# A change to a kernel

A Trainium2 kernel in Tile. Each change is traced through the code before it is run; then its result is given, and at the end why.

## The reference

~~~python
import jax, jax.numpy as jnp
from jax import lax
import numpy as np
D_MODEL = 1024
BATCH = 1
SEQ = 2048
DEPTH = 1
N_HEADS = 8
HEAD_DIM = 64
N_KV_HEADS = 2
GQA_GROUP = N_HEADS // N_KV_HEADS
ATTN_WIDTH = N_HEADS * HEAD_DIM
WINDOW = 128
BLOCK = 128
CONV_WIDTH = D_MODEL - ATTN_WIDTH
CONV_GROUPS = 8
CONV_K = 3
MIX_WIDTH = ATTN_WIDTH + CONV_WIDTH
KV_WIDTH = N_KV_HEADS * HEAD_DIM
IN_COLS = ATTN_WIDTH + 2 * KV_WIDTH + 3 * CONV_WIDTH
D_FF = 4 * D_MODEL
EPS = 1e-6
NEG_INF = -1e30
kernel_name = "hymba_swa_sink_shortconv_relu2"
def rms_norm(x, g):
    xf = x.astype(jnp.float32)
    y = xf * lax.rsqrt(jnp.mean(xf * xf, axis=-1, keepdims=True) + EPS)
    return (y * g.astype(jnp.float32)).astype(x.dtype)
def swa_sink_attention(q, k, v, sinks):
    b, s = q.shape[0], q.shape[1]
    nb = s // BLOCK
    qb = q.reshape(b, nb, BLOCK, N_KV_HEADS, GQA_GROUP, HEAD_DIM)
    pad = ((0, 0), (BLOCK, 0), (0, 0), (0, 0))
    kp = jnp.pad(k, pad).reshape(b, nb + 1, BLOCK, N_KV_HEADS, HEAD_DIM)
    vp = jnp.pad(v, pad).reshape(b, nb + 1, BLOCK, N_KV_HEADS, HEAD_DIM)
    kw = jnp.concatenate([kp[:, :-1], kp[:, 1:]], axis=2)
    vw = jnp.concatenate([vp[:, :-1], vp[:, 1:]], axis=2)
    scale = HEAD_DIM ** -0.5
    sc = jnp.einsum('bnqhgd,bnkhd->bnhgqk', qb, kw).astype(jnp.float32) * scale
    blk = jnp.arange(nb)[:, None] * BLOCK
    qpos = blk + jnp.arange(BLOCK)[None, :]
    kpos = blk - BLOCK + jnp.arange(2 * BLOCK)[None, :]
    delta = qpos[:, :, None] - kpos[:, None, :]
    mask = (delta >= 0) & (delta < WINDOW) & (kpos[:, None, :] >= 0)
    sc = jnp.where(mask[None, :, None, None], sc, NEG_INF)
    sink = jnp.broadcast_to(sinks.astype(jnp.float32).reshape(1, 1, N_KV_HEADS, GQA_GROUP, 1, 1),
                            sc.shape[:-1] + (1,))
    p = jax.nn.softmax(jnp.concatenate([sc, sink], axis=-1), axis=-1)[..., :-1]
    o = jnp.einsum('bnhgqk,bnkhd->bnqhgd', p.astype(v.dtype), vw)
    return o.reshape(b, s, ATTN_WIDTH)
def short_conv(u, w):
    s = u.shape[1]
    up = jnp.pad(u, ((0, 0), (CONV_K - 1, 0), (0, 0)))
    out = w[0] * up[:, 0:s]
    for i in range(1, CONV_K):
        out = out + w[i] * up[:, i:i + s]
    return out
def setup_inputs(seed: int = 0) -> dict:
    key = jax.random.key(seed)
    ks = jax.random.split(key, 14)
    f32 = jnp.float32
    def nrm(k, shape, scale):
        return jax.random.normal(k, shape, f32) * scale
    return {
        "x": nrm(ks[0], (BATCH, SEQ, D_MODEL), 1.0),
        "attn_norm_g": 1.0 + nrm(ks[1], (DEPTH, D_MODEL), 0.02),
        "w_in": nrm(ks[2], (DEPTH, D_MODEL, IN_COLS), D_MODEL ** -0.5),
        "q_norm_g": 1.0 + nrm(ks[3], (DEPTH, HEAD_DIM), 0.02),
        "k_norm_g": 1.0 + nrm(ks[4], (DEPTH, HEAD_DIM), 0.02),
        "sinks": nrm(ks[5], (DEPTH, N_HEADS), 0.5),
        "conv_w": nrm(ks[6], (DEPTH, CONV_K, CONV_WIDTH), CONV_K ** -0.5),
        "attn_out_g": 1.0 + nrm(ks[7], (DEPTH, ATTN_WIDTH), 0.02),
        "conv_out_g": 1.0 + nrm(ks[8], (DEPTH, CONV_WIDTH), 0.02),
        "w_out": nrm(ks[9], (DEPTH, MIX_WIDTH, D_MODEL), MIX_WIDTH ** -0.5),
        "mlp_norm_g": 1.0 + nrm(ks[10], (DEPTH, D_MODEL), 0.02),
        "w_up": nrm(ks[11], (DEPTH, D_MODEL, D_FF), D_MODEL ** -0.5),
        "w_down": nrm(ks[12], (DEPTH, D_FF, D_MODEL), D_FF ** -0.5),
    }
def reference(x, attn_norm_g, w_in, q_norm_g, k_norm_g, sinks, conv_w,
              attn_out_g, conv_out_g, w_out, mlp_norm_g, w_up, w_down):
    b, s, _ = x.shape
    for l in range(DEPTH):
        h = rms_norm(x, attn_norm_g[l])
        z = h @ w_in[l]
        o0 = ATTN_WIDTH
        o1 = o0 + KV_WIDTH
        o2 = o1 + KV_WIDTH
        o3 = o2 + CONV_WIDTH
        o4 = o3 + CONV_WIDTH
        q = z[..., :o0].reshape(b, s, N_HEADS, HEAD_DIM)
        k = z[..., o0:o1].reshape(b, s, N_KV_HEADS, HEAD_DIM)
        v = z[..., o1:o2].reshape(b, s, N_KV_HEADS, HEAD_DIM)
        gate_b = z[..., o2:o3]
        gate_c = z[..., o3:o4]
        xc = z[..., o4:]
        q = rms_norm(q, q_norm_g[l])
        k = rms_norm(k, k_norm_g[l])
        y_attn = swa_sink_attention(q, k, v, sinks[l])
        y_conv = gate_b * short_conv(gate_c * xc, conv_w[l])
        y = jnp.concatenate([rms_norm(y_attn, attn_out_g[l]),
                             rms_norm(y_conv, conv_out_g[l])], axis=-1)
        x = x + y @ w_out[l]
        hm = rms_norm(x, mlp_norm_g[l])
        x = x + jnp.square(jax.nn.relu(hm @ w_up[l])) @ w_down[l]
    return x
_drawn_inputs = setup_inputs
def setup_inputs(seed=0):
    import zlib
    import numpy as np
    out = dict(_drawn_inputs(seed))
    spreads = {}
    factors = {'q_norm_g': 4.636,
     'k_norm_g': 5.784,
     'sinks': 64.0,
     'attn_out_g': 75.3,
     'conv_out_g': 77.999,
     'mlp_norm_g': 14.421}
    for name, (base, spread) in spreads.items():
        noise = np.random.default_rng([zlib.crc32(name.encode()), seed]).standard_normal(out[name].shape)
        drawn = base * np.exp(spread * noise) if base else spread * noise
        out[name] = __import__('jax').numpy.asarray(drawn.astype(out[name].dtype))
    for name, factor in factors.items():
        out[name] = (out[name] * factor).astype(out[name].dtype)
    return out
~~~

## The kernel

This version passes the check below. Lines that stand in the diff are not repeated here, as marked.

~~~python
from contextlib import ExitStack
import concourse.bass as bass
import concourse.tile as tile
from concourse import mybir
from concourse._compat import with_exitstack
# ... lines 6 to 11 stand in the diff
P = 128
D = 1024
S = 2048
KD = D // P
HEADS, KVH, DH = 8, 2, 64
GQ = HEADS // KVH
AW = HEADS * DH
CW = D - AW
NCT = CW // P
DFF = 4 * D
EPS = 1e-6
NEG = -1e30
O_K = AW
O_V = O_K + KVH * DH
O_B = O_V + KVH * DH
O_C = O_B + CW
O_X = O_C + CW
CH = 512
NT = CH // P
NCHUNK = S // CH
# ... lines 32 to 37 stand in the diff
    tc: tile.TileContext,
    x: bass.AP,
    attn_norm_g: bass.AP,
    w_in: bass.AP,
    q_norm_g: bass.AP,
    k_norm_g: bass.AP,
    sinks: bass.AP,
    conv_w: bass.AP,
    attn_out_g: bass.AP,
    conv_out_g: bass.AP,
    w_out: bass.AP,
    mlp_norm_g: bass.AP,
    w_up: bass.AP,
    w_down: bass.AP,
    out: bass.AP,
):
    nc = tc.nc
    xf = x[0]
    of = out[0]
    wi, wo, wu, wd = w_in[0], w_out[0], w_up[0], w_down[0]
# ... lines 58 to 64 stand in the diff
        return psum.tile([P, 512], F32, tag=tag, name=name, bufs=BANKS[tag])
    def row(tag, name, bufs, dt=F32):
        return pool.tile([P, D], dt, tag=tag, name=name, bufs=bufs)
    mhalf = const.tile([P, 16], F32, name="mhalf")
    nc.gpsimd.memset(mhalf, -0.5)
    ident = const.tile([P, P], F32, name="ident")
    nc.gpsimd.memset(ident, 1.0)
    nc.gpsimd.affine_select(
        ident, ident, pattern=[[-1, P]], compare_op=ALU.is_equal, fill=0.0, base=0, channel_multiplier=1
    )
    def rsqrt_mean(dst, src, n, width, name):
        ms = pool.tile([P, width], F32, tag=f"ms{width}", name=f"ms_{name}", bufs=2)
        nc.vector.tensor_scalar(ms, src, 1.0 / n, EPS, op0=ALU.mult, op1=ALU.add)
        nc.gpsimd.tensor_tensor(dst, ms, mhalf[:, :width], op=ALU.pow)
    def weights(src_list, name, gains=None):
        raw = pool.tile([P, 2048], F32, tag="raw", name=f"raw_{name}", bufs=2)
        for dst, src in src_list(raw):
            nc.sync.dma_start(dst, src)
        hl = pool.tile([P, 2, 2048], F32R, tag="whl", name=f"w_{name}", bufs=2)
        if gains is None:
            nc.scalar.copy(hl[:, 0, :], raw)
            nc.vector.tensor_tensor(hl[:, 1, :], raw, hl[:, 0, :].bitcast(F32), op=ALU.subtract)
        else:
            w = 2048 // len(gains)
            for i, g in enumerate(gains):
                r = slice(i * w, (i + 1) * w)
                nc.scalar.activation(hl[:, 0, r], raw[:, r], AF.Copy, scale=g)
                nc.vector.scalar_tensor_tensor(
                    hl[:, 1, r], raw[:, r], g, hl[:, 0, r].bitcast(F32), op0=ALU.mult, op1=ALU.subtract
                )
        return hl
    def cols256(w, c0):
        def src(raw):
            return [(raw.rearrange("p (k c) -> p k c", k=KD), w[:, c0 : c0 + 256].rearrange("(k p) c -> p k c", p=P))]
        return src
    def mm3(ps, st, mv, first, last):
        nc.tensor.matmul(ps, st(0), mv(0), start=first, stop=False)
        nc.tensor.matmul(ps, st(0), mv(1), start=False, stop=False)
        nc.tensor.matmul(ps, st(1), mv(0), start=False, stop=last)
    def norm_transpose(src, gb, dst, t, name):
        xt = row("xt", f"xt_{name}", 2)
        nc.sync.dma_start(xt, src)
        junk = pool.tile([P, CH + 2], F32, tag="s2", name=f"junk_{name}", bufs=4).bitcast(BF16)[:, :D]
        ss = pool.tile([P, 1], F32, tag="ss", name=f"ss_{name}", bufs=2)
        nc.scalar.activation(junk, xt, AF.Square, accum_out=ss)
        rs = pool.tile([P, 1], F32, tag="rs", name=f"rs_{name}", bufs=2)
        rsqrt_mean(rs, ss, D, 1, name)
        nc.vector.scalar_tensor_tensor(xt, xt, rs, gb, op0=ALU.mult, op1=ALU.mult)
        for kk in range(0, KD, 4):
            pt = bank("tr", f"pt_{name}_{kk}")
            for j in range(4):
                nc.tensor.transpose(pt[:, j * P : (j + 1) * P], xt[:, (kk + j) * P : (kk + j + 1) * P], ident)
            p3 = pt.rearrange("p (k t) -> p k t", k=4)
            dh = dst[0][:, kk : kk + 4, t * P : (t + 1) * P]
            dl = dst[1][:, kk : kk + 4, t * P : (t + 1) * P]
            nc.scalar.copy(dh, p3)
            nc.vector.tensor_tensor(dl, p3, dh.bitcast(F32), op=ALU.subtract)
    def gain_row(g, name):
# ... lines 123 to 145 stand in the diff
    nc.scalar.dma_start(g_qk[:, 0, :], q_norm_g[0].partition_broadcast(P))
    nc.scalar.dma_start(g_qk[:, 1, :], k_norm_g[0].partition_broadcast(P))
    nc.gpsimd.tensor_scalar(g_qk[:, 0, :], g_qk[:, 0, :], DH**-0.5, None, op0=ALU.mult)
    sink = const.tile([P, HEADS], F32, name="sink")
    nc.scalar.dma_start(sink, sinks[0].partition_broadcast(P))
    nsink = const.tile([P, HEADS], F32, name="nsink")
    nc.gpsimd.tensor_scalar(nsink, sink, -1.0, None, op0=ALU.mult)
    cw = const.tile([P, NCT, 3], F32, name="cw")
    for t in range(3):
        nc.scalar.dma_start(cw[:, :, t], conv_w[0][t].rearrange("(i p) -> p i", p=P))
    g_y = const.tile([P, 2, NCT], F32, name="g_y")
    for kv in range(KVH):
        nc.scalar.dma_start(
            g_y[kv * DH : (kv + 1) * DH, 0, :],
            attn_out_g[0][kv * GQ * DH : (kv + 1) * GQ * DH].rearrange("(i d) -> d i", d=DH),
        )
# ... lines 162 to 172 stand in the diff
                hl = weights(cols256(wi, pc * 256), f"qkv{c}_{pc}")
                w4 = hl.rearrange("p s (k c) -> p s k c", k=KD)
                for t in range(NT):
                    ps = bank("mm", f"pz{c}_{pc}_{t}")[:, :256]
                    for k in range(KD):
                        mm3(
                            ps,
                            lambda s, k=k, t=t: h[s][:, k, t * P : (t + 1) * P],
                            lambda s, k=k: w4[:, s, k, :],
                            k == 0,
                            k == KD - 1,
# ... lines 184 to 303 stand in the diff
                        lambda s, k=k: w4[:, s, k, i * P : (i + 1) * P],
                        lambda s, k=k: h[s][:, k, :],
# ... lines 306 to 324 stand in the diff
                nc.gpsimd.tensor_copy(halo[:, ct, :], u[:, CH : CH + 2])
                y = pool.tile([P, CH + 2], F32, tag="s2", name=f"y_{nm}_{i}", bufs=4)[:, :CH]
                nc.vector.tensor_scalar(y, u[:, :CH], cw[:, ct, 0:1], None, op0=ALU.mult)
                for tap in (1, 2):
                    nc.vector.scalar_tensor_tensor(
# ... lines 330 to 339 stand in the diff
                yt.append(yh)
                nc.scalar.copy(yh[:, 0], y)
                nc.gpsimd.tensor_tensor(yh[:, 1], y, yh[:, 0].bitcast(F32), op=ALU.subtract)
                if ct == 0:
                    nc.scalar.activation(ssc, y, AF.Square)
# ... lines 345 to 414 stand in the diff
        ps = bank("at", f"pu_{nm}")
        for k in range(KD):
            mm3(
                ps,
                lambda s, k=k: w4[:, s, k, ft * P : (ft + 1) * P],
                lambda s, k=k: hm[c][s][:, k, :],
                k == 0,
                k == KD - 1,
            )
        f = pool.tile([P, 2, CH], F32R, tag="ff", name=f"ff_{nm}", bufs=NFF)
        rl = pool.tile([P, CH + 2], F32, tag="s2", name=f"rl_{nm}", bufs=4)[:, :CH]
        nc.scalar.activation(rl, ps, AF.Relu)
        nc.gpsimd.tensor_tensor(rl, rl, rl, op=ALU.mult)
        nc.scalar.copy(f[:, 0], rl)
        nc.vector.tensor_tensor(f[:, 1], rl, f[:, 0].bitcast(F32), op=ALU.subtract)
        ff[2 * u + ft, c] = f
    NTT = TOK // P
# ... lines 432 to 439 stand in the diff
            r = half * TOK + t * P
            a = row("acc", f"acc{half}_{t}", 8)
            nc.sync.dma_start(a, x1_dram[r : r + P, :])
            acc.append(a)
        for fb in range(NB):
            nm = f"{half}_{fb}"
            ff = {}
            if fb == 0:
                pieces = [weights(cols256(wu, fb * FB + u * 256), f"wu_{nm}_{u}") for u in range(2)]
                for c in range(2):
                    for u in range(2):
                        for ft in range(2):
                            up(pieces[u], nm, u, ft, c, hm, ff)
            else:
                for u in range(2):
                    hl = weights(cols256(wu, fb * FB + u * 256), f"wu_{nm}_{u}")
                    for c in range(2):
                        for ft in range(2):
                            up(hl, nm, u, ft, c, hm, ff)
            if fb == NB - 1 and half + 1 < NHALF:
                hm = prepare_half(half + 1)
            for dh in range(2):
                cs = slice(dh * 512, (dh + 1) * 512)
                def src(raw, fb=fb, cs=cs):
                    return [
                        (
                            raw.rearrange("p (j c) -> p j c", j=NJ),
                            wd[fb * FB : (fb + 1) * FB, cs].rearrange("(j p) c -> p j c", p=P),
                        )
                    ]
                hl = weights(src, f"wd_{nm}_{dh}")
                w4 = hl.rearrange("p s (j c) -> p s j c", j=NJ)
                for t in range(NTT):
                    c, q = divmod(t, NT)
                    ps = bank("mm", f"pd_{nm}_{t}_{dh}")
                    for j in range(NJ):
                        mm3(
                            ps,
                            lambda s, j=j: ff[j, c][:, s, q * P : (q + 1) * P],
                            lambda s, j=j: w4[:, s, j, :],
                            j == 0,
                            j == NJ - 1,
                        )
                    nc.vector.tensor_tensor(acc[t][:, cs], ps, acc[t][:, cs], op=ALU.add)
                    if fb == NB - 1:
                        r = half * TOK + t * P
                        nc.sync.dma_start(of[r : r + P, cs], acc[t][:, cs])
_INS = ['x', 'attn_norm_g', 'w_in', 'q_norm_g', 'k_norm_g', 'sinks', 'conv_w', 'attn_out_g', 'conv_out_g', 'w_out', 'mlp_norm_g', 'w_up', 'w_down']
_OUTS = [((1, 2048, 1024), 'float32')]
def kernel(**inputs):
    import numpy as _np
    import concourse.bacc as _bacc
    import concourse.tile as _tile
    from concourse import mybir as _mybir
    from concourse.bass_utils import run_bass_kernel_spmd as _run
    nc = _bacc.Bacc("TRN2", target_bir_lowering=False, num_devices=1)
    arrays, args = {}, []
    for name in _INS:
        a = _np.ascontiguousarray(inputs[name])
        arrays[f"in_{name}_dram"] = a
        args.append(nc.dram_tensor(f"in_{name}_dram", a.shape, _mybir.dt.from_np(a.dtype), kind="ExternalInput").ap())
    for i, (shape, dtype) in enumerate(_OUTS):
        dt = _mybir.dt.from_np(_np.dtype(dtype))
        args.append(nc.dram_tensor(f"out_{i}_dram", shape, dt, kind="ExternalOutput").ap())
    with _tile.TileContext(nc) as tc:
        hymba_layer(tc, *args)
    r = _run(nc, [arrays], core_ids=[0])
    got = tuple(r.results[0][f"out_{i}_dram"] for i in range(len(_OUTS)))
    return got[0]
~~~

## The check

Each version is built for the chip and then run in the instruction-level simulator with its race detector on. The run must end, and the outputs must be finite and agree with the reference within bounds. A version can fail by a data race, a semaphore race, a deadlock, NaN or inf, wrong values, a read of memory that it has not written, or a refusal by the build. The simulator fills memory that was never written with NaN and refuses most reads of bytes that still belong to an earlier tile. Tile gives a tile its slot at its first write; tiles of one tag take their slots in the order in which the code first writes them, while other ready work may be reordered; a deadlock over slots is found when the kernel is built.

## Change 1, to the kernel above

~~~diff
--- before.py
+++ after.py
@@ -6,6 +6,7 @@
 F32 = mybir.dt.float32
 F32R = mybir.dt.float32r
 BF16 = mybir.dt.bfloat16
+I32 = mybir.dt.int32
 AF = mybir.ActivationFunctionType
 ALU = mybir.AluOpType
 AX = mybir.AxisListType
@@ -32,6 +33,7 @@
 TOK = 1024
 FB = 512
 NFF = 9
+F0, F1, F2, F3, FA, FB_ = 14,2,10,10,7,1
 @with_exitstack
 def hymba_layer(
     ctx: ExitStack,
@@ -58,7 +60,7 @@
     const = ctx.enter_context(tc.tile_pool(name="const", bufs=1))
     pool = ctx.enter_context(tc.tile_pool(name="work", bufs=1))
     psum = ctx.enter_context(tc.tile_pool(name="psum", bufs=1, space=bass.MemoryType.PSUM))
-    BANKS = {"mm": 3, "at": 3, "po": 1, "tr": 1}
+    BANKS = {"mm": 3, "at": 4, "tr": 1}
     dram = ctx.enter_context(tc.tile_pool(name="dram", bufs=1, space=bass.MemoryType.DRAM))
     x1_dram = dram.tile([S, D], F32, name="x1_dram")
     def bank(tag, name):
@@ -123,23 +125,24 @@
         gb = row("gb", name, 1)
         nc.scalar.dma_start(gb, g[0].partition_broadcast(P))
         return gb
-    def prepare(src, r0, gb, pool_, tag, name):
-        dst = [pool_.tile([P, KD, CH], F32R, tag=f"{tag}{s}", name=f"{tag}{s}_{name}", bufs=1) for s in range(2)]
+    def parts(pool_, tag, name):
+        return [pool_.tile([P, KD, CH], F32R, tag=f"{tag}{s}", name=f"{tag}{s}_{name}", bufs=1) for s in range(2)]
+    def prepare(src, r0, gb, dst, name):
         for t in range(NT):
             r = r0 + t * P
             norm_transpose(src[r : r + P, :], gb, dst, t, f"{name}_{t}")
-        return dst
+            yield
     g_attn = gain_row(attn_norm_g, "g_attn")
-    h = prepare(xf, 0, g_attn, pool, "h", "a0")
-    mask = const.tile([P, 3, P], F32, name="mask")
-    nc.gpsimd.memset(mask, 0.0)
-    for i in (0, 2):
-        nc.gpsimd.affine_select(
-            mask[:, i, :], mask[:, i, :], pattern=[[1, P]], compare_op=ALU.is_gt, fill=NEG, base=0, channel_multiplier=-1
-        )
+    h = parts(pool, "h", "a0")
+    for _ in prepare(xf, 0, g_attn, h, "a0"):
+        pass
+    later = const.tile([P, P], I32, name="later")
+    nc.gpsimd.memset(later, 1)
     nc.gpsimd.affine_select(
-        mask[:, 1, :], mask[:, 1, :], pattern=[[-1, P]], compare_op=ALU.is_ge, fill=NEG, base=0, channel_multiplier=1
+        later, later, pattern=[[1, P]], compare_op=ALU.is_gt, fill=0.0, base=0, channel_multiplier=-1
     )
+    neg = const.tile([P, 1], F32, name="neg")
+    nc.gpsimd.memset(neg, NEG)
     ones = const.tile([P, 1], F32, name="ones")
     nc.gpsimd.memset(ones, 1.0)
     g_qk = const.tile([P, 2, DH], F32, name="g_qk")
@@ -162,11 +165,12 @@
     nc.scalar.dma_start(g_y[:, 1, :], conv_out_g[0].rearrange("(i p) -> p i", p=P))
     halo = const.tile([P, NCT, 2], F32, name="halo")
     nc.gpsimd.memset(halo, 0.0)
+    g_mlp = None
     with tc.tile_pool(name="mix", bufs=1) as mix:
-        kw = mix.tile([P, 4, 2, P], F32R, name="kw")
-        vz = mix.tile([P, 2, 2, 4, DH], F32R, name="vz")
-        for i in range(2):
-            nc.gpsimd.memset(vz[:, i, :, 1:3, :].bitcast(F32), 0.0)
+        kw = mix.tile([P, 2, KVH, 2, P], F32R, name="kw")
+        vz = mix.tile([P, 2, KVH, 2, 2, DH], F32R, name="vz")
+        for kv in range(KVH):
+            nc.gpsimd.memset(vz[:, :, kv, 1, 1 - kv, :].bitcast(F32), 0.0)
         def project_qkv(c, h):
             z = [row("acc", f"z{c}_{t}", 8) for t in range(NT)]
             for pc in range(3):
@@ -184,120 +188,147 @@
                         )
                     nc.scalar.copy(z[t][:, pc * 256 : (pc + 1) * 256], ps)
             return z
-        def attention(b, zt, t, ra):
+        nh = HEADS + KVH
+        def qk_norm(b, zt):
             nm = f"b{b}"
-            nh = HEADS + KVH
             own = b % 2
             zqk = zt[:, : nh * DH].rearrange("p (h d) -> p h d", h=nh)
-            st = mix.tile([P, nh + KVH, 2 * DH], F32R, tag="st", name=f"st_{nm}", bufs=1)
-            stf = st.bitcast(F32)
-            sq = stf[:, :nh, DH:]
-            nc.gpsimd.tensor_tensor(sq, zqk, zqk, op=ALU.mult)
+            sq = mix.tile([P, nh, DH], F32, tag="sq", name=f"sq_{nm}", bufs=1)
+            nc.scalar.activation(sq, zqk, AF.Square)
             ssq = mix.tile([P, nh], F32, tag="ssq", name=f"ssq_{nm}", bufs=2)
             nc.vector.tensor_reduce(ssq, sq, axis=AX.X, op=ALU.add)
             rq = mix.tile([P, nh], F32, tag="rq", name=f"rq_{nm}", bufs=2)
             rsqrt_mean(rq, ssq, DH, nh, nm)
             nc.vector.tensor_tensor(zqk, zqk, rq[:, :, None].to_broadcast([P, nh, DH]), op=ALU.mult)
             for i, (h0, h1) in enumerate(((0, HEADS), (HEADS, nh))):
-                nc.gpsimd.tensor_tensor(
+                nc.vector.tensor_tensor(
                     zqk[:, h0:h1], zqk[:, h0:h1], g_qk[:, i, None, :].to_broadcast([P, h1 - h0, DH]), op=ALU.mult
                 )
-            nc.scalar.copy(st[:, :nh, :DH], zqk)
-            nc.vector.tensor_tensor(st[:, :nh, DH:], zqk, stf[:, :nh, :DH], op=ALU.subtract)
-            nc.gpsimd.tensor_copy(st[:, nh:, :DH], stf[:, HEADS:nh, DH:])
-            nc.gpsimd.tensor_copy(st[:, nh:, DH:], stf[:, HEADS:nh, :DH])
-            zv = zt[:, O_V:O_B].rearrange("p (h d) -> p h d", h=KVH)
-            nc.scalar.copy(vz[:, own, 0, 0:4:3, :], zv)
-            nc.vector.tensor_tensor(
-                vz[:, own, 1, 0:4:3, :], zv, vz[:, own, 0, 0:4:3, :].bitcast(F32), op=ALU.subtract
-            )
-            qt = mix.tile([P, HEADS, P], F32R, tag="qt", name=f"qt_{nm}", bufs=1)
-            for hb in range(2):
-                pt = bank("at", f"ptq_{nm}_{hb}")
-                for j in range(4):
-                    nc.tensor.transpose(pt[:, j * P : (j + 1) * P], stf[:, hb * 4 + j, :], ident)
-                nc.scalar.copy(qt[:, hb * 4 : hb * 4 + 4, :].rearrange("p h q -> p (h q)"), pt)
-            pt = bank("at", f"ptk_{nm}")
+            for kv in range(KVH):
+                zv = zt[:, O_V + kv * DH : O_V + (kv + 1) * DH]
+                vh = vz[:, own, kv, :, kv, :]
+                nc.scalar.copy(vh, zv[:, None, :].to_broadcast([P, 2, DH]))
+                nc.vector.tensor_tensor(vz[:, own, kv, 0, 1 - kv, :], zv, vh[:, 0, :].bitcast(F32), op=ALU.subtract)
+        def qk_transpose(b, zt):
+            nm = f"b{b}"
+            own = b % 2
+            lo, hi = slice(0, DH), slice(DH, P)
+            qt = mix.tile([P, HEADS // 2, 2, P], F32R, tag="qt", name=f"qt_{nm}", bufs=1)
+            pt = bank("at", f"ptq_{nm}")
             for j in range(4):
-                nc.tensor.transpose(pt[:, j * P : (j + 1) * P], stf[:, HEADS + j, :], ident)
-            nc.scalar.copy(kw[:, :, own, :], pt.rearrange("p (j k) -> p j k", j=4))
-            blocks = (0, 1) if b else (0,)
-            nk = len(blocks) * P
-            mk = mask[:, 1 - own : 3 - own, :].rearrange("p b k -> p (b k)")[:, :nk]
-            sc = mix.tile([P, HEADS, 2 * P], F32, tag="sc", name=f"sc_{nm}", bufs=1)
+                nc.tensor.transpose(pt[:, j * P : (j + 1) * P], zt[:, j * P : (j + 1) * P], ident)
+            pk = bank("at", f"ptk_{nm}")[:, :P]
+            nc.tensor.transpose(pk, zt[:, O_K:O_V], ident)
+            p3 = pt.rearrange("p (j q) -> p j q", j=4)
+            for i, (a, o) in enumerate(((lo, hi), (hi, lo))):
+                nc.scalar.copy(qt[a, :, i, :], p3[a])
+                nc.vector.tensor_tensor(qt[o, :, i, :], p3[a], qt[a, :, i, :].bitcast(F32), op=ALU.subtract)
+                nc.scalar.copy(kw[a, i, i, own, :], pk[a])
+                nc.scalar.copy(kw[o, 1 - i, i, own, :], pk[a])
+                nc.vector.tensor_tensor(kw[o, i, i, own, :], pk[a], kw[a, i, i, own, :].bitcast(F32), op=ALU.subtract)
+                nc.vector.tensor_tensor(
+                    kw[a, 1 - i, i, own, :], pk[a], kw[a, i, i, own, :].bitcast(F32), op=ALU.subtract
+                )
+            return qt
+        def softmax(b, qt):
+            nm = f"b{b}"
+            nk = (2 if b else 1) * P
+            own = b % 2
+            sc = mix.tile([P, HEADS, P], F32, tag="sc", name=f"sc_{nm}", bufs=1)
             for pr in range(HEADS // 2):
                 kv = pr * 2 // GQ
-                ps = bank("at", f"psc_{nm}_{pr}").rearrange("p (h k) -> p h k", h=2)
+                ps = bank("at", f"psc_{nm}_{pr}").rearrange("p (h s k) -> p h s k", h=2, s=2)
                 for j in range(2):
                     for r in range(2):
                         nc.tensor.matmul(
-                            ps[:, j, :nk],
-                            qt[:, pr * 2 + j, :],
-                            kw[:, 2 * r + kv, :, :].rearrange("p b k -> p (b k)")[:, :nk],
+                            ps[:, j].rearrange("p s k -> p (s k)")[:, :nk],
+                            qt[:, pr, j, :],
+                            kw[:, r, kv, :, :].rearrange("p s k -> p (s k)")[:, :nk],
                             start=r == 0,
                             stop=r == 1,
                         )
-                nc.vector.tensor_tensor(
-                    sc[:, pr * 2 : pr * 2 + 2, :nk],
-                    ps[:, :, :nk],
-                    mk[:, None, :].to_broadcast([P, 2, nk]),
-                    op=ALU.add,
-                )
+                s2 = sc[:, pr * 2 : pr * 2 + 2, :]
+                nc.scalar.copy(s2, ps[:, :, own, :])
+                for j in range(2):
+                    other = ps[:, j, 1 - own, :] if b else neg.to_broadcast([P, P])
+                    nc.vector.copy_predicated(s2[:, j, :], later, other)
             ngm = mix.tile([P, HEADS], F32, tag="ngm", name=f"ngm_{nm}", bufs=2)
-            nc.vector.tensor_reduce(ngm, sc[:, :, :nk], axis=AX.X, op=ALU.max, negate=True)
+            nc.vector.tensor_reduce(ngm, sc, axis=AX.X, op=ALU.max, negate=True)
             nc.vector.tensor_tensor(ngm, ngm, nsink, op=ALU.min)
             den = mix.tile([P, HEADS], F32, tag="den", name=f"den_{nm}", bufs=2)
             for hd in range(HEADS):
                 nc.scalar.activation(
-                    sc[:, hd, :nk],
-                    sc[:, hd, :nk],
-                    AF.Exp,
-                    bias=ngm[:, hd : hd + 1],
-                    accum_out=den[:, hd : hd + 1],
+                    sc[:, hd, :], sc[:, hd, :], AF.Exp, bias=ngm[:, hd : hd + 1], accum_out=den[:, hd : hd + 1]
                 )
             es = mix.tile([P, HEADS], F32, tag="es", name=f"es_{nm}", bufs=2)
             nc.vector.tensor_tensor(es, sink, ngm, op=ALU.add)
             nc.scalar.activation(es, es, AF.Exp)
             nc.vector.tensor_tensor(den, den, es, op=ALU.add)
             nc.vector.reciprocal(den, den)
-            for hd in range(HEADS):
-                nc.vector.tensor_scalar(sc[:, hd, :nk], sc[:, hd, :nk], den[:, hd : hd + 1], None, op0=ALU.mult)
-            po = bank("po", f"po_{nm}")
-            n_mm = 2 * len(blocks) * 3
-            i_mm = 0
+            nc.vector.tensor_tensor(sc, sc, den[:, :, None].to_broadcast([P, HEADS, P]), op=ALU.mult)
+            return sc
+        def values(b, sc, fill):
+            nm = f"b{b}"
+            own = b % 2
+            def transposed(kv):
+                pt = bank("at", f"ptp_{nm}_{kv}")
+                for j in range(GQ):
+                    nc.tensor.transpose(pt[:, j * P : (j + 1) * P], sc[:, kv * GQ + j, :], ident)
+                pp = [
+                    mix.tile([P, 2, 512], F32R, tag="pp", name=f"pp_{nm}_{kv}_{i}", bufs=4)
+                    for i in range(2 if b else 1)
+                ]
+                p0 = pp[0]
+                nc.scalar.copy(p0[:, 0, :], pt)
+                nc.vector.tensor_tensor(p0[:, 1, :], pt, p0[:, 0, :].bitcast(F32), op=ALU.subtract)
+                if b:
+                    for i in range(2):
+                        full, part = (p[:, i, :].rearrange("p (j q) -> p j q", j=GQ) for p in pp)
+                        nc.gpsimd.affine_select(
+                            part,
+                            full,
+                            pattern=[[0, GQ], [1, P]],
+                            compare_op=ALU.is_ge,
+                            fill=0.0,
+                            base=0,
+                            channel_multiplier=-1,
+                        )
+                        nc.vector.tensor_tensor(full, full.bitcast(F32), part.bitcast(F32), op=ALU.subtract)
+                    return [(1 - own, pp[0]), (own, pp[1])]
+                return [(own, pp[0])]
+            pps = [transposed(kv) for kv in range(KVH)]
+            fill(FA)
+            po = []
             for kv in range(KVH):
-                for kb in blocks:
-                    pt = bank("at", f"ptp_{nm}_{kv}_{kb}")
-                    for j in range(GQ):
-                        nc.tensor.transpose(
-                            pt[:, j * P : (j + 1) * P], sc[:, kv * GQ + j, kb * P : (kb + 1) * P], ident
-                        )
-                    pp = mix.tile([P, 2, 512], F32R, tag="pp", name=f"pp_{nm}_{kv}_{kb}", bufs=2)
-                    nc.scalar.copy(pp[:, 0, :], pt)
-                    nc.vector.tensor_tensor(pp[:, 1, :], pt, pp[:, 0, :].bitcast(F32), op=ALU.subtract)
-                    v = vz[:, kb].rearrange("p s (v c) d -> p s v (c d)", v=KVH)
-                    for sv, sp in ((0, 0), (0, 1), (1, 0)):
-                        nc.tensor.matmul(
-                            po, v[:, sv, kv, :], pp[:, sp, :], start=i_mm == 0, stop=i_mm == n_mm - 1
-                        )
-                        i_mm += 1
+                ps = bank("at", f"po_{nm}_{kv}")
+                po.append(ps)
+                n_mm = 2 * len(pps[kv])
+                for i, (part, slot, pp) in enumerate([(pa, sl, p) for sl, p in pps[kv] for pa in range(2)]):
+                    v = vz[:, slot, kv, part].rearrange("p c d -> p (c d)")
+                    nc.tensor.matmul(ps, v, pp[:, part, :], start=i == 0, stop=i == n_mm - 1)
+                if not kv:
+                    fill(FB_)
+            o = pool.tile([P, CH + 2], F32, tag="s2", name=f"o_{nm}", bufs=4)[:, :CH]
+            for kv in range(KVH):
+                a, z_ = (slice(kv * DH, (kv + 1) * DH), slice((1 - kv) * DH, (2 - kv) * DH))
+                nc.scalar.copy(o[a], po[kv][z_])
+                nc.vector.tensor_tensor(o[a], po[kv][a], o[a], op=ALU.add)
             at = pool.tile([P, 2, NCT, P], F32R, tag="ff", name=f"at_{nm}", bufs=NFF)
-            po3 = po.rearrange("p (i q) -> p i q", i=NCT)
-            nc.scalar.copy(at[:, 0], po3)
-            nc.vector.tensor_tensor(at[:, 1], po3, at[:, 0].bitcast(F32), op=ALU.subtract)
-            sqa = sc[:, :2, :].rearrange("p h (a q) -> p (h a) q", a=2)
-            nc.scalar.activation(sqa, po3, AF.Square)
-            ssa = sc[:, 2, :P]
-            nc.vector.tensor_reduce(ssa, sqa.rearrange("p i q -> p q i"), axis=AX.X, op=ALU.add)
-            pa = bank("tr", f"pa_{nm}")
-            nc.tensor.matmul(pa[:, :1], ssa, ones, start=True, stop=True)
-            rsqrt_mean(ra[:, t : t + 1], pa[:, :1], AW, 1, nm + "o")
-            return at
+            ah, al = (at[:, i].rearrange("p i q -> p (i q)") for i in range(2))
+            nc.scalar.copy(ah, o)
+            nc.vector.tensor_tensor(al, o, ah.bitcast(F32), op=ALU.subtract)
+            nc.scalar.activation(o, o, AF.Square)
+            nc.vector.tensor_tensor(o[:, : 2 * P], o[:, : 2 * P], o[:, 2 * P :], op=ALU.add)
+            nc.vector.tensor_tensor(o[:, :P], o[:, :P], o[:, P : 2 * P], op=ALU.add)
+            return at, o
+        def attn_rstd(b, sqa, dst):
+            pa = bank("tr", f"pa_b{b}")
+            nc.tensor.matmul(pa[:, :1], sqa[:, :P], ones, start=True, stop=True)
+            rsqrt_mean(dst, pa[:, :1], AW, 1, f"b{b}o")
         def conv_pair(c, h, j, yt, ssc):
             nm = f"c{c}_{j}"
-            def group(hl, i, what):
+            def group(hl, ps, i):
                 w4 = hl.rearrange("p s (k c) -> p s k c", k=KD)
-                ps = bank("mm", f"p{what}_{nm}_{i}")
                 for k in range(KD):
                     mm3(
                         ps,
@@ -306,19 +337,23 @@
                         k == 0,
                         k == KD - 1,
                     )
-                return ps
+                    if k < KD - 1:
+                        yield
             hl = weights(cols256(wi, O_C + j * 256), f"wc_{nm}")
             gc = []
             for i in range(2):
-                ps = group(hl, i, "c")
+                ps = bank("mm", f"pc_{nm}_{i}")
+                yield from group(hl, ps, i)
                 g = pool.tile([P, CH + 2], F32, tag="s2", name=f"u_{nm}_{i}", bufs=4)
                 nc.scalar.copy(g[:, 2:], ps)
                 gc.append(g)
+                yield
             hl = weights(cols256(wi, O_X + j * 256), f"wx_{nm}")
             conv = []
             for i in range(2):
                 ct = 2 * j + i
-                ps = group(hl, i, "x")
+                ps = bank("mm", f"px_{nm}_{i}")
+                yield from group(hl, ps, i)
                 u = gc[i]
                 nc.gpsimd.tensor_copy(u[:, :2], halo[:, ct, :])
                 nc.vector.tensor_tensor(u[:, 2:], ps, u[:, 2:], op=ALU.mult)
@@ -330,10 +365,12 @@
                         y, u[:, tap : tap + CH], cw[:, ct, tap : tap + 1], y, op0=ALU.mult, op1=ALU.add
                     )
                 conv.append(y)
+                yield
             hl = weights(cols256(wi, O_B + j * 256), f"wb_{nm}")
             for i in range(2):
                 ct = 2 * j + i
-                ps = group(hl, i, "b")
+                ps = bank("mm", f"pb_{nm}_{i}")
+                yield from group(hl, ps, i)
                 y = conv[i]
                 nc.vector.tensor_tensor(y, ps, y, op=ALU.mult)
                 yh = pool.tile([P, 2, CH], F32R, tag="ff", name=f"yt_{nm}_{i}", bufs=NFF)
@@ -345,70 +382,106 @@
                 else:
                     nc.scalar.activation(y, y, AF.Square)
                     nc.gpsimd.tensor_tensor(ssc, ssc, y, op=ALU.add)
-        def out_projection(c, at, yt, ra, rc):
-            x1 = []
+                yield
+        def out_projection(c, part, ys, rs, x1):
+            for dh in range(2):
+                cs = slice(dh * 512, (dh + 1) * 512)
+                def src(raw, cs=cs):
+                    r3 = raw.rearrange("p (i c) -> p i c", i=NCT)
+                    if part:
+                        return [(r3, wo[AW:, cs].rearrange("(i p) c -> p i c", p=P))]
+                    return [
+                        (
+                            r3[kv * DH : (kv + 1) * DH],
+                            wo[kv * GQ * DH : (kv + 1) * GQ * DH, cs].rearrange("(i d) c -> d i c", d=DH),
+                        )
+                        for kv in range(KVH)
+                    ]
+                gains = [g_y[:, part, i : i + 1] for i in range(NCT)]
+                hl = weights(src, f"wo{c}_{part}_{dh}", gains)
+                w4 = hl.rearrange("p s (i c) -> p s i c", i=NCT)
+                for t in range(NT):
+                    ps = bank("mm", f"pout{c}_{part}_{dh}_{t}")
+                    for i in range(NCT):
+                        def y(s, i=i, t=t):
+                            return ys[i][:, s, t * P : (t + 1) * P] if part else ys[t][:, s, i, :]
+                        mm3(ps, y, lambda s, i=i: w4[:, s, i, :], i == 0, i == NCT - 1)
+                        if i < NCT - 1:
+                            yield
+                    nc.vector.scalar_tensor_tensor(
+                        x1[t][:, cs], ps, rs[:, t : t + 1], x1[t][:, cs], op0=ALU.mult, op1=ALU.add
+                    )
+                    if dh and not part:
+                        r = (c * NT + t) * P
+                        nc.sync.dma_start(x1_dram[r : r + P, :], x1[t])
+                    yield
+        def besides(c, h, yt, rc, x1, nxt):
+            ssc = mix.tile([P, CH], F32, tag="ssc", name=f"ssc{c}", bufs=1)
+            for j in range(2):
+                yield from conv_pair(c, h, j, yt, ssc)
             for t in range(NT):
                 r = (c * NT + t) * P
                 xr = row("acc", f"x1_{c}_{t}", 8)
                 nc.sync.dma_start(xr, xf[r : r + P, :])
                 x1.append(xr)
-            for dh in range(2):
-                cs = slice(dh * 512, (dh + 1) * 512)
-                for part in range(2):
-                    def src(raw, part=part, cs=cs):
-                        r3 = raw.rearrange("p (i c) -> p i c", i=NCT)
-                        if part:
-                            return [(r3, wo[AW:, cs].rearrange("(i p) c -> p i c", p=P))]
-                        return [
-                            (
-                                r3[kv * DH : (kv + 1) * DH],
-                                wo[kv * GQ * DH : (kv + 1) * GQ * DH, cs].rearrange("(i d) c -> d i c", d=DH),
-                            )
-                            for kv in range(KVH)
-                        ]
-                    gains = [g_y[:, part, i : i + 1] for i in range(NCT)]
-                    hl = weights(src, f"wo{c}_{part}_{dh}", gains)
-                    w4 = hl.rearrange("p s (i c) -> p s i c", i=NCT)
+            out = out_projection(c, 1, yt, rc, x1)
+            nxt = nxt()
+            for i, _ in enumerate(nxt):
+                if i == 0:
+                    pc = bank("tr", f"pc{c}")
                     for t in range(NT):
-                        ps = bank("mm", f"pout{c}_{part}_{dh}_{t}")
-                        for i in range(NCT):
-                            def y(s, i=i, t=t):
-                                return yt[i][:, s, t * P : (t + 1) * P] if part else at[t][:, s, i, :]
-                            mm3(ps, y, lambda s, i=i: w4[:, s, i, :], i == 0, i == NCT - 1)
-                        rs = (ra, rc)[part]
-                        nc.vector.scalar_tensor_tensor(
-                            x1[t][:, cs], ps, rs[:, t : t + 1], x1[t][:, cs], op0=ALU.mult, op1=ALU.add
-                        )
-                        if part and dh:
-                            r = (c * NT + t) * P
-                            nc.sync.dma_start(x1_dram[r : r + P, :], x1[t])
-        def mixers(c, h):
+                        nc.tensor.matmul(pc[:, t : t + 1], ssc[:, t * P : (t + 1) * P], ones, start=True, stop=True)
+                    rsqrt_mean(rc, pc[:, :NT], CW, NT, f"rc{c}")
+                yield
+                for _ in range(4):
+                    next(out)
+                    yield
+            yield from out
+        def mixers(c, h, nxt):
             z = project_qkv(c, h)
-            at, yt = [], []
+            at, yt, x1 = [], [], []
             ra = pool.tile([P, NT], F32, tag="ra", name=f"ra{c}", bufs=2)
             rc = pool.tile([P, NT], F32, tag="rc", name=f"rc{c}", bufs=2)
-            ssc = mix.tile([P, CH], F32, tag="ssc", name=f"ssc{c}", bufs=1)
+            steps = besides(c, h, yt, rc, x1, nxt)
+            def fill(n):
+                for _ in range(n):
+                    next(steps, None)
+            qk_norm(c * NT, z[0])
+            fill(F0)
+            sqa = None
             for t in range(NT):
-                at.append(attention(c * NT + t, z[t], t, ra))
-                if t % 2:
-                    conv_pair(c, h, t // 2, yt, ssc)
-            pc = bank("tr", f"pc{c}")
-            for t in range(NT):
-                nc.tensor.matmul(pc[:, t : t + 1], ssc[:, t * P : (t + 1) * P], ones, start=True, stop=True)
-            rsqrt_mean(rc, pc[:, :NT], CW, NT, f"rc{c}")
-            return at, yt, ra, rc
-        for c in range(NCHUNK - 1):
-            m = mixers(c, h)
-            h = prepare(xf, (c + 1) * CH, g_attn, pool, "h", f"a{c + 1}")
-            out_projection(c, *m)
-        m = mixers(NCHUNK - 1, h)
+                b = c * NT + t
+                qt = qk_transpose(b, z[t])
+                fill(F1)
+                sc = softmax(b, qt)
+                if t + 1 < NT:
+                    qk_norm(b + 1, z[t + 1])
+                fill(F2)
+                if t:
+                    attn_rstd(b - 1, sqa, ra[:, t - 1 : t])
+                fill(F3)
+                a, sqa = values(b, sc, fill)
+                at.append(a)
+            fill(1000)
+            attn_rstd(b, sqa, ra[:, NT - 1 : NT])
+            return out_projection(c, 0, at, ra, x1)
+        for c in range(NCHUNK):
+            if c + 1 < NCHUNK:
+                def nxt(c=c):
+                    nonlocal h
+                    h = parts(pool, "h", f"a{c + 1}")
+                    return prepare(xf, (c + 1) * CH, g_attn, h, f"a{c + 1}")
+            else:
+                def nxt():
+                    nonlocal h, g_mlp
+                    h = parts(pool, "h", "m0_0")
+                    g_mlp = gain_row(mlp_norm_g, "g_mlp")
+                    return prepare(x1_dram, 0, g_mlp, h, "m0_0")
+            out = mixers(c, h, nxt)
+            if c + 1 < NCHUNK:
+                for _ in out:
+                    pass
     late = ctx.enter_context(tc.tile_pool(name="late", bufs=1))
-    g_mlp = gain_row(mlp_norm_g, "g_mlp")
-    def prepare_half(half):
-        return [
-            prepare(x1_dram, half * TOK + c * CH, g_mlp, late if c else pool, "m" if c else "h", f"m{half}_{c}")
-            for c in range(TOK // CH)
-        ]
     def up(hl, fb, u, ft, c, hm, ff):
         nm = f"{fb}_{2 * u + ft}_{c}"
         w4 = hl.rearrange("p s (k c) -> p s k c", k=KD)
@@ -432,8 +505,19 @@
     NJ = FB // P
     NB = DFF // FB
     NHALF = S // TOK
-    hm = prepare_half(0)
-    out_projection(NCHUNK - 1, *m)
+    def prepare_half(half):
+        hm = []
+        for c in range(TOK // CH):
+            dst = parts(late if c else pool, "m" if c else "h", f"m{half}_{c}")
+            hm.append(dst)
+            for _ in prepare(x1_dram, half * TOK + c * CH, g_mlp, dst, f"m{half}_{c}"):
+                pass
+        return hm
+    hm = [h, parts(late, "m", "m0_1")]
+    for _ in prepare(x1_dram, CH, g_mlp, hm[1], "m0_1"):
+        pass
+    for _ in out:
+        pass
     for half in range(NHALF):
         acc = []
         for t in range(NTT):
~~~

### Trace

**Step 1. The hunks in order.**
- `I32` and the fill counts `F0..FB_ = 14,2,10,10,7,1` are added.
- PSUM tags become mm 3, at 4, tr 1.
- `prepare` becomes a generator with its tiles from `parts` (tags h0/h1, m0/m1).
- `mask` is replaced by `later` [P,P] int32 and `neg` [P,1].
- `kw` is [P,2,2,2,P] and `vz` is [P,2,2,2,2,64], each with a block slot of size 2.
- `attention` is split into `qk_norm`, `qk_transpose`, `softmax`, `values` and `attn_rstd`. Tags include sq, qt, sc, pp (4 bufs), s2, ff.
- `conv_pair` and `out_projection` yield between matmul groups. `besides` chains them with the next `prepare`.
- `mixers` interleaves these by `fill`. The last chunk prepares m0_0 early.

**Step 2. Space.** PSUM is 3+4+1 = 8 banks. In SBUF per partition:
- `st` 6144 B becomes `sq` 2560 B.
- `sc` goes from 8192 to 4096 B.
- `pp` goes from 8192 to 16384 B.
- `kw`, `vz` and `qt` stay at 4096 B each.
- `mask` 1536 B becomes `later` 512 B plus the small `neg`.

The net is about -500 B, so there is no growth.

**Step 3. Score layout.** For i=0, a=lo, o=hi, the writes give kw[lo,0,0]=Khi, kw[hi,1,0]=Khi, kw[hi,0,0]=Klo, kw[lo,1,0]=Klo. For i=1 the same layout results for kv=1: r=0 is [Khi|Klo] and r=1 is [Klo|Khi]. `qt` holds [qhi|qlo] for j=0 and [qlo|qhi] for j=1. Summing over r gives all four products for either j. All slices start at partition 0 or 64. Each VectorE subtraction has one PSUM and one SBUF input, within the one-PSUM-input limit in the Trainium skill's PSUM page.

**Step 4. Mask folding.** `later` is 1 where k - q > 0. `sc` starts from the own block, and `copy_predicated` inserts `ps[:, j, 1 - own, :]` where k > q. That is exactly the window of 128: own keys with k <= q, previous keys with k > q. For b=0, `neg` is inserted and the exponential gives 0. At b=0 only `nk`=128 columns, slot 0, are read, and own=0 has been written.

**Step 5. Is K of the previous block intact when softmax reads it?** `kw` is written in `qk_transpose(b)`, which stands directly before `softmax(b)` apart from a fill. At b=1 slot 1 is written and slot 0 holds block 0. The next write of slot 0 is in `qk_transpose(2)`, after `softmax(1)`. K is correct.

**Step 6. Splitting P.** `part` keeps q - k >= 0, the own share. `full - part` leaves the previous share. The return is `[(1 - own, pp[0]), (own, pp[1])]`, so `pp[0]` multiplies V of the previous block. Four `pp` tiles live at once meet four bufs. For kv, part 0 has vhi in column half kv and vlo in the other; part 1 has vhi and the zeroed half. Adding the halves into `o[a]` gives the three products. The algebra holds if slot `1 - own` contains block b-1.

**Step 7. Does slot `1 - own` of `vz` still contain block b-1?** V is written in `qk_norm`, through `vh = vz[:, own, kv, :, kv, :]` and the subtraction into `vz[:, own, kv, 0, 1 - kv, :]`. The order in `mixers` is `softmax(b, qt)`, then `qk_norm(b + 1, z[t + 1])`, then the fills, then `values(b, sc, fill)`. Run by hand:
- Before the loop: `qk_norm(0)` writes slot 0 = V0.
- t=0, b=0: `qk_norm(1)` writes slot 1 = V1. `values(0)` reads only slot 0, V0. Correct.
- t=1, b=1: `qk_norm(2)` has own=0 and writes slot 0 = V2. `values(1)` then reads slot 1-own = 0 for the previous share and gets V2 where V0 is needed.
- t=2, b=2: `qk_norm(3)` writes slot 1 = V3. `values(2)` reads slot 1, needing V1, and gets V3.
- t=3, b=3: the guard `t + 1 < NT` skips the norm. Slot 0 holds V2, which is correct.
- Chunk 1, t=0, b=4: `qk_norm(4)` wrote slot 0, then `qk_norm(5)` writes slot 1 = V5. `values(4)` needs V3 there and reads V5.

`vz` is one tile with two slots, made once. Tile follows dependencies in code order, so the later read waits for the overwrite. The access is ordered and the bytes are written and finite; only the contents are wrong. Splitting `attention` moved the write of V ahead of the previous block's last use, while the write of K stayed behind it.

**Step 8. Size of the error.** It hits b=1,2,4,5,6,8,9,10,12,13,14, that is 11 of 16 blocks. In each, query q has 127 - q keys in the previous block, so for early queries nearly the whole softmax mass weights V from the following block, unrelated random rows. The attention output then passes a gain scaled by 75.3, `w_out` and the MLP. This is far above rounding.

**Step 9. Slots of the fillers.**
- Tag s2 (4): u0, u1, y0 and one `o` fill it. y1 takes u0's slot after y0's taps, none of which wait on y1. `o(b-1)` is released by `attn_rstd(b - 1)` before `o(b)`.
- Tag ff (9): 4 `at` + 4 `yt` per chunk, all read by projections coded before the next chunk's.
- Tag acc (8): 4 z and 4 x1; chunk c's x1 reuse slots whose stores are already coded.
- Tag mm: only one fill group is open at a time.

No cycle appears.

**Step 10. Generators.** `out_projection` yields 2·4·4 = 32 times and `besides` calls `next(out)` 16 times, so `StopIteration` does not leak. `besides` has 96 + 20 + 16 = 132 yields. The fills ask for 14 + 120, and `next(steps, None)` absorbs the excess. `h` is replaced only after both conv pairs are coded. `rc` is written before the first `next(out)`. The m0_0 preparation reads `x1_dram` rows 0..511, stored in chunk 0.

**Step 11. Weighing.** No printed line gives a build refusal, deadlock or unordered access. The overwritten V slot is certain on every schedule, because dependency tracking enforces it. The forecast is a run that ends with finite outputs that disagree with the reference, from block 1 on.

Verdict before the run: it gives wrong values (chance of passing: 3 in 100).

### Result

The version gave wrong values.

~~~text
output 0 (1, 2048, 1024): relative error 6.088e-01 (under 2e-2 is asked for); farthest at (0, 1540, 331): -665.5021362304688 for 669.8368530273438
~~~

## Trying a fix

Step 7 found this fault. The relative error of 6.088e-01 is its overwritten V slot. Row 1540 of the message is query 4 of block 12, where `values(12)` reads V of block 13 instead of block 11. V must be written after `values(b - 1)`, as K is.

~~~diff
--- before.py
+++ after.py
@@ -192,5 +192,4 @@
         def qk_norm(b, zt):
             nm = f"b{b}"
-            own = b % 2
             zqk = zt[:, : nh * DH].rearrange("p (h d) -> p h d", h=nh)
             sq = mix.tile([P, nh, DH], F32, tag="sq", name=f"sq_{nm}", bufs=1)
@@ -205,4 +204,7 @@
                     zqk[:, h0:h1], zqk[:, h0:h1], g_qk[:, i, None, :].to_broadcast([P, h1 - h0, DH]), op=ALU.mult
                 )
+        def qk_transpose(b, zt):
+            nm = f"b{b}"
+            own = b % 2
             for kv in range(KVH):
                 zv = zt[:, O_V + kv * DH : O_V + (kv + 1) * DH]
@@ -210,7 +212,4 @@
                 nc.scalar.copy(vh, zv[:, None, :].to_broadcast([P, 2, DH]))
                 nc.vector.tensor_tensor(vz[:, own, kv, 0, 1 - kv, :], zv, vh[:, 0, :].bitcast(F32), op=ALU.subtract)
-        def qk_transpose(b, zt):
-            nm = f"b{b}"
-            own = b % 2
             lo, hi = slice(0, DH), slice(DH, P)
             qt = mix.tile([P, HEADS // 2, 2, P], F32R, tag="qt", name=f"qt_{nm}", bufs=1)
~~~

Now `qk_transpose(b)` writes V of block b after `values(b - 1)` and before `values(b)`, also across chunks, so slot `1 - own` holds block b-1. The early `qk_norm(b + 1)` and the fills stay. No tile, bank or count changes, and `zt` was already read there by the transposes. The remaining risk is a second numeric fault hidden under the large error; the traced score and P algebra gives none. Chance of passing: 95 in 100.

The patched version passed the check.

The run confirms that the patched version passes the simulator's check; it was not run on a chip. The patch cures the fault: `qk_transpose(b)` refills its V slot only after `values(b - 1)`, the last read of the block that the slot held. It gives up the early split of V beside `qk_norm(b + 1)`, whose normalisation of q and k stays early.

## Why change 1 failed

The rule comes from the code: a slot of a buffer may be refilled only after the last read, in code order, of the block it holds. Before the change one call of `attention` wrote V of its block and finished all its reads before the next call began, so the two slots of `vz` were enough. A chip would be harmed too, since the program itself stores the wrong block before the read.

The trace in hindsight. The forecast was right, and by the real cause. Step 7 decided it, and the patched version, which moves only the V writes, passes. Recounting gives the same 11 blocks, the same 132 yields of `besides` against 14 + 120 asked, and 512 B saved before the small `neg`, which fits the trace's "about -500 B".

Step 8 goes too far with "nearly the whole softmax mass": `den` also includes `es`, the sink term, and sinks are scaled by 64, so only the share left to keys is mostly in the previous block. The measured error settles its size claim. The version was built and its run ended with finite values, which bears out "No cycle appears" in step 9. The pass leaves no sign of a second fault.

To carry over. When a change computes the next block's inputs ahead of the current block's last stage, list every buffer whose slots the moved code picks by its own index, and check that the old contents of the slot have no reader still to come in code order. Within one tile, Tile orders conflicting accesses as coded, which does not keep the old contents for a later read.
